# A change to a kernel

A Trainium2 kernel in raw Bass. Each change is traced through the code before it is run; then its result is given, and at the end why.

## The inputs

From the reference program:

~~~python
D_MODEL = 1024
BATCH = 1
SEQ = 128
DEPTH = 2
DEC_BATCH = 1
DEC_SEQ = 256
PAST_LEN = 128
GRID_W = 64
EPS = 1e-6
HEADS_A = 4
DK_A = 128
DV_A = 128
CONV_K = 5
CHUNK_A = 64
HEADS_B = 4
DK_B = 64
DV_B = 128
CHUNK_B = 64
HEADS_C = 8
KV_HEADS_C = 2
HEAD_DIM_C = 64
GROUP_C = HEADS_C // KV_HEADS_C
WINDOW = 128
Q_BLOCK = 128
ROPE_BASE = 10000.0
N_EXPERTS = 16
D_EXPERT = 512
EC_CAPACITY = 2
ADA_CHUNKS = 6
IN_SIZES = (
    HEADS_A * DK_A, HEADS_A * DK_A, HEADS_A * DV_A, HEADS_A * DV_A,
    HEADS_A, HEADS_A, HEADS_A, HEADS_A,
    HEADS_B * DK_B, HEADS_B * DK_B, HEADS_B * DV_B, HEADS_B * DV_B,
    HEADS_B, HEADS_B, HEADS_B, HEADS_B,
    HEADS_C * HEAD_DIM_C, KV_HEADS_C * HEAD_DIM_C, KV_HEADS_C * HEAD_DIM_C,
    D_MODEL, D_MODEL, D_MODEL,
)
N_IN = sum(IN_SIZES)
CONV_CH_A = 2 * HEADS_A * DK_A + HEADS_A * DV_A
kernel_name = "hybrid_diffusion_delta_mlstm_swa_ec_step"
~~~

The reference program's inputs, by name, type and shape:

~~~text
x_prompt: float32 [1, 128, 1024]
x_sample: float32 [1, 256, 1024]
cache_attn_k: float32 [1, 2, 128, 2, 64]
cache_attn_v: float32 [1, 2, 128, 2, 64]
state_delta: float32 [1, 2, 2, 4, 128, 128]
state_mlstm_c: float32 [1, 2, 2, 4, 64, 128]
state_mlstm_n: float32 [1, 2, 2, 4, 64]
state_mlstm_m: float32 [1, 2, 2, 4]
c: float32 [1, 1024]
c_ctx: float32 [1024]
ada_w: float32 [2, 1024, 6144]
ada_b: float32 [2, 6144]
norm1_g: float32 [2, 1024]
norm2_g: float32 [2, 1024]
w_in: float32 [2, 1024, 7456]
conv_qkv_a: float32 [2, 5, 1536]
delta_a_log: float32 [2, 2, 4]
delta_dt_bias: float32 [2, 2, 4]
delta_norm_g: float32 [2, 128]
mlstm_i_bias: float32 [2, 2, 4]
mlstm_f_bias: float32 [2, 2, 4]
mlstm_norm_g: float32 [2, 128]
attn_sink: float32 [2, 8]
w_branch_a: float32 [2, 512, 1024]
w_branch_b: float32 [2, 512, 1024]
w_branch_c: float32 [2, 512, 1024]
w_out: float32 [2, 1024, 1024]
w_router: float32 [2, 1024, 16]
w_expert_gate: float32 [2, 16, 1024, 512]
w_expert_up: float32 [2, 16, 1024, 512]
w_expert_down: float32 [2, 16, 512, 1024]
final_norm_g: float32 [1024]
~~~

## The kernel

This version passes the check below. Parts that the changes do not touch are left out, as marked.

~~~python
from contextlib import ExitStack
import concourse.bass as bass
from concourse import mybir
F32 = mybir.dt.float32
ALU = mybir.AluOpType
ACT = mybir.ActivationFunctionType
AX = mybir.AxisListType.X
D = 1024
KT = D // 128
SEQ, DSEQ, PAST = 128, 256, 128
N = SEQ + DSEQ
TILES = N // 128
GROUPS = ((0, 0, SEQ), (1, SEQ, N))
DEPTH = 2
EPS = 1e-6
H = 4
CH = 64
DKB, VA = 64, 132
CONV_K = 5
PADW = 2 + SEQ + 4 + DSEQ + 2
HC, DC = 8, 64
NE = 16
CAP_S, CAP_P = 2 * DSEQ // NE, 2 * SEQ // NE
ROWS = CAP_S + CAP_P
SLOT_E = 64
NEG = -1.0e30
ADA_BLOCKS = 6 * D // 512
C_QA, C_GATE_A, C_QB, C_VB, C_OB, C_GATE_B, C_QC, C_KC, C_G = 0, 2048, 2064, 2576, 3088, 3600, 3616, 4128, 4384
RING = 4
MIX_BLOCKS = 3 * 3 + 2
HEAD_BLOCKS = ADA_BLOCKS + 9
ADA_GROUPS = 3
PLAIN_BLOCKS = HEAD_BLOCKS + MIX_BLOCKS
LAYER_BLOCKS = PLAIN_BLOCKS + 3 * NE
Q_BLOCK = ADA_BLOCKS + 7 + 3
def loads_in_slot(last):
    return sum(8 if i == Q_BLOCK else 1 for i in range(last % RING, last + 1, RING))
E_UNROLL = 4
assert PLAIN_BLOCKS % RING == 0 and (3 * E_UNROLL) % RING == 0
BATCHES = ((0, 0, 0), (0, 1, 0), (1, 0, 1), (2, 0, 1), (2, 1, 1), (1, 1, 1))
NB = len(BATCHES)
LEVELS = (1, 2, 4, 8, 16, 32)
class Track:
    def __init__(self, sem, steps, base):
        self.sem, self.steps, self.made, self.base = sem, list(steps), 0, base
        self.per = len(self.steps)
        self.number = {s: i + 1 for i, s in enumerate(self.steps)}
        assert len(self.number) == self.per
    def at(self, l, step):
        return l * self.per + self.base + self.number[step]
    def before(self, l):
        return l * self.per + self.base
    def mark(self, step):
        assert self.steps[self.made % self.per] == step, (self.steps[self.made % self.per], step)
        self.made += 1
        return self.sem
    def looped(self, turns, body):
        self.made += (turns - 1) * body
# ... lines 59 to 100 left out
    where, cols, at = {}, [], 0
# ... lines 102 to 106 left out
def build_step(nc, args):
# ... lines 108 to 113 left out
    with ExitStack() as ctx:
        def sb(name, words):
            return ctx.enter_context(nc.sbuf_tensor(name, [128, words], F32))
        def sem(name):
            return ctx.enter_context(nc.semaphore(name))
        PS = ctx.enter_context(nc.psum_tensor("PS", [128, 8, 512], F32))
# ... lines 120 to 123 left out
        mod_b = sb("mod", 48 * 2)
# ... lines 125 to 130 left out
        ada_rows = sb("ada_rows", 512)
        small = sb("small", 1696)
        arena = sb("arena", 22304)
        xT = xT_b[:, :].rearrange("p (k n) -> p k n", k=KT)
        hT = hT_b[:, :].rearrange("p (k n) -> p k n", k=KT)
        mod = mod_b[:, :].rearrange("p (c v) -> p c v", v=2)
        def K(name):
            a, n = where[name]
            return const[:, a:a + n]
        def carve(base, at, *shape):
            n = 1
            for s in shape:
                n *= s
            assert at + n <= base.shape[1], (at, n)
            v = base[:, at:at + n]
            if len(shape) == 2:
                v = v.rearrange("p (a b) -> p a b", a=shape[0])
            if len(shape) == 3:
                v = v.rearrange("p (a b c) -> p a b c", a=shape[0], b=shape[1])
            if len(shape) == 4:
                v = v.rearrange("p (a b c d) -> p a b c d", a=shape[0], b=shape[1], c=shape[2])
            return v
        class Place:
            def __init__(self, base, at=0):
                self.base, self.at = base, at
            def __call__(self, *shape):
                n = 1
                for s in shape:
                    n *= s
                v = carve(self.base, self.at, *shape)
                self.at += n
                return v
        def over(ap, axis, n):
            shape = list(ap.shape)
            shape.insert(axis, n)
            return ap.unsqueeze(axis).broadcast_to(shape)
        P = Place(small)
# ... lines 168 to 206 left out
        A = Place(arena)
        yT = [A(H, N) for _ in range(3)]
        phase0 = A.at
        A = Place(arena, phase0)
        qkvT = A(3 * H, N)
        pads = A(4, PADW)
        acc = A(2, PADW - 4)
        states = A(2, 2, H, 128)
        S512 = [A(H, 128) for _ in range(15)]
        (G2, dec, dinc, dstr, vb, kbg, kd, Lm, LT, av, aT, X, XT, Wm, qd) = S512
        A = Place(arena, phase0 - 2 * H * N)
        Mb = [A(H, 128) for _ in range(5)]
        er = A(H, 128)
        uv, wT, vn, Sd = Mb[0:4]
        nrm = acc
        A = Place(arena, phase0)
        qkbT = A(4, N)
        kb_tok = A(TILES, 256)
        v_aug = A(TILES, H, VA)
# ... lines 226 to 233 left out
        A = Place(arena, phase0)
# ... lines 235 to 247 left out
        A = Place(arena, phase0 + KT * N)
# ... lines 249 to 251 left out
        A = Place(arena, 0)
# ... lines 253 to 263 left out
        A = Place(arena, e0 + NE // 2 * D)
# ... lines 265 to 271 left out
        rng = range
        steps = {
            "ring_used": [("block", i) for i in rng(LAYER_BLOCKS)],
            "pre_pe": ["rows", "x"], "pre_act": ["vec", "x"], "pre_dve": ["clear", "x"],
            "ada_pe": ["vec"] + [s for n in rng(3) for s in (("rows", n), ("tr", n))],
            "ada_act": ["vec", "rate"] + [("rows", n) for n in rng(3)], "ada_dve": [("mod", n) for n in rng(3)],
            "nrm_pe": ["ss0", "ss1"], "nrm_act": ["sq0", "sqrt0", "h0", "sq1", "sqrt1", "h1"],
            "nrm_dve": ["rstd0", "xn0", "rstd1", "xn1"],
            "gate_pe": ["proj", "cum"], "gate_act": ["exp", "ln", "ecum"], "gate_dve": ["biased", "lf", "args", "done"],
# ... lines 281 to 295 left out
               + [("s", b, 0), ("vn", b, 1)] + ([("vk", b + 1)] if b + 1 < NB else []) + [("s", b, 1)]
               + ([("qk", b + 1), ("la", b + 1)] if b + 1 < NB else [])],
            "delta_pool": [("m", b) for b in rng(NB)],
            "z_pe": [("z", j) for j in rng(4)] + ["ss"], "z_act": [("z", j) for j in rng(4)] + ["sq", "root"],
            "z_dve": ["root", ("y", 0)],
            "mp_pe": [("qk", j) for j in rng(4)] + [("kt", t) for t in rng(3)] + [("v", t) for t in rng(3)]
            + [("o", t) for t in rng(3)],
# ... lines 303 to 343 left out
        def base(name):
            return RING if name == "ring_used" else 7 if name.startswith("ex_") else 1
        T = {name: Track(sem(name), s, base(name)) for name, s in steps.items()}
# ... lines 347 to 354 left out
        final_stored = sem("final_stored")
        final_pe, final_act, final_dve = sem("final_pe"), sem("final_act"), sem("final_dve")
        apart = {e: sem(f"apart_{e}") for e in ("pe", "pool")}
        ADA_IN_BATCH = {1: 1, 3: 2}
        VEC_LOADS, STORES = 15, 13
        STATE_LOADS = 12
        def prime(eng, kind):
            for name in by_engine[kind]:
                eng.sem_inc(T[name].sem, base(name))
        done = {name: T[name].sem for name in T}
        def at(name, l, step):
            return T[name].at(l, step)
        def at_block(l, eg, i, back=0):
            return at("ring_used", l, ("block", i)) - 3 * back + eg * (3 * E_UNROLL)
        def at_expert(name, l, eg, step, back=0):
            per_expert = T[name].per // NE
            return at(name, l, step) - back * per_expert + eg * (E_UNROLL * per_expert)
        block = ctx.enter_context(nc.Block())
        @block.sync
        def _(sp):
            def load_block(l, i, src, e=None):
                sp.wait_ge(T["ring_used"].sem, l * LAYER_BLOCKS + 1 + i + (0 if e is None else e * 3))
                kt = src.shape[1]
                dst = ring[:, (i % RING) * KT * 512:(i % RING + 1) * KT * 512].rearrange("p (k n) -> p k n", k=kt)
                sp.dma_start(dst[:, :, 0:src.shape[2]], src).then_inc(slot_in[i % RING], 16)
            def rows(w, l, c0, c1):
                return w[ds(l, 1), :, c0:c1].rearrange("a (k p) n -> p (a k) n", p=128)
            sp.dma_start(const[:, :], consts).then_inc(start_in, 16)
# ... lines 383 to 389 left out
                def load_ada(i, n):
                    for b in range(4 * n, 4 * n + 4):
                        load_block(l, i + b % 4, rows(ada_w, l, 512 * b, 512 * b + 512))
                    return i + 4
                def load_merge(i, r, w):
                    load_block(l, i, rows(w, l, 0, D))
                    for h in range(2):
                        c0 = C_G + r * D + 512 * h
                        load_block(l, i + 1 + h, rows(w_in, l, c0, c0 + 512))
                    return i + 3
# ... lines 400 to 438 left out
                def load(dst, src, which=0, slow=False):
                    pool.sem_inc(apart["pool"], 1)
                    pool.dma_start(dst, src, allow_slow_non_contiguous=slow).then_inc((vec_in, state_in, stored)[which], 16)
                    count[which] += 1
                def bcast(dst, src):
                    load(dst, src.partition_broadcast(128) if len(src.shape) == 1 else src.broadcast_to([128] + list(src.shape[1:])))
# ... lines 445 to 511 left out
        def _(pe):
            mm = nc.tensor.matmul
            ident, ones = K("ident"), K("ones")
            def tr(out, in_, n=128):
                return nc.tensor.transpose(out, in_, ident[0:n, 0:n])
            def block_view(i, kt=KT):
                return ring[:, (i % RING) * KT * 512:(i % RING + 1) * KT * 512].rearrange("p (k n) -> p k n", k=kt)
            def landed(l, i, e=None):
                whole = loads_in_slot(LAYER_BLOCKS - RING + i % RING)
                pe.wait_ge(slot_in[i % RING], l * (16 * whole) + 16 * loads_in_slot(i)
                           + (0 if e is None else e * (48 // RING)))
            def used(i):
                return T["ring_used"].mark(("block", i))
            def channels(i, c, out):
                w = block_view(i)
                for k in range(KT):
                    ins = mm(out, w[:, k, 128 * c:128 * c + 128], hT[:, k, :], start=k == 0, stop=k == KT - 1)
                return ins
            def tokens(i, t, out, c0=0, c1=512):
                w = block_view(i)
                for k in range(KT):
                    ins = mm(out, hT[:, k, 128 * t:128 * t + 128], w[:, k, c0:c1], start=k == 0, stop=k == KT - 1)
                return ins
            def column_sums(l, which):
                pe.wait_ge(done["nrm_act"], at("nrm_act", l, f"sq{which}"))
                for k in range(KT):
                    ins = mm(PS[:, 5, 0:N], ones, norm_sq[:, k, :], start=k == 0, stop=k == KT - 1)
                ins.then_inc(T["nrm_pe"].mark(f"ss{which}"), 1)
            prime(pe, "pe")
            pe.wait_ge(start_in, 16 * 6)
            tr(PS[:, 7, 384:408], cond_rows[0:24, :], 24).then_inc(T["pre_pe"].mark("rows"), 1)
            pe.wait_ge(T["pre_act"].sem, T["pre_act"].at(0, "vec"))
            for k in range(KT):
                for t in range(TILES):
# ... lines 546 to 549 left out
            with pe.Fori(0, DEPTH) as l:
                blk = 0
                pe.wait_ge(vec_in, 16 * VEC_LOADS + l * (16 * VEC_LOADS))
                pe.wait_ge(T["cb_dve"].sem, T["cb_dve"].before(l))
                tr(PS[:, 6, 0:125], vec_row[0:125, :], 125).then_inc(T["ada_pe"].mark("vec"), 1)
                column_sums(l, 0)
                def ada_block(blk, n, bank, b):
                    landed(l, blk)
                    w = block_view(blk)
                    for k in range(KT):
                        for q in range(4):
                            ins = mm(PS[32 * q:32 * q + 2, bank, 128 * b:128 * b + 128], condT[:, 2 * k:2 * k + 2],
                                     w[:, k, 128 * q:128 * q + 128], start=k == 0, stop=k == KT - 1)
                    ins.then_inc(used(blk), 1)
                    if b == 3:
                        pe.drain().then_inc(T["ada_pe"].mark(("rows", n)), 1)
                    return blk + 1
                def ada_turn(n, bank):
                    pe.wait_ge(done["ada_act"], at("ada_act", l, ("rows", n)))
                    for b in range(4):
                        ins = tr(PS[:, bank, 128 * b:128 * b + 128], ada_rows[:, 128 * b:128 * b + 128])
                    ins.then_inc(T["ada_pe"].mark(("tr", n)), 1)
                for b in range(4):
                    blk = ada_block(blk, 0, 7, b)
                ada_turn(0, 7)
                pe.wait_ge(done["nrm_act"], at("nrm_act", l, "h0"))
                for t in range(TILES):
# ... lines 577 to 599 left out
                for j in range(8):
                    pe.wait_ge(done["conv_act"], at("conv_act", l, ("sq", j)))
                    mm(PS[:, j, 0:N], ones, (X if j % 2 else XT).rearrange("p h s -> p (h s)")[:, 0:N],
                       start=True, stop=True).then_inc(T["conv_pe"].mark(("ss", j)), 1)
                def heads_of(h):
                    return (2 * h, 2 * h + 1)
                def delta_row(b):
                    pe.wait_ge(done["delta_dve"], at("delta_dve", l, ("g2", b)))
                    mm(PS[:, 0, :], ones, G2.rearrange("p h s -> p (h s)"), start=True, stop=True)\
                        .then_inc(T["delta_pe"].mark(("row", b)), 1)
                def delta_tok(b):
                    t = BATCHES[b][0]
                    tok = slice(128 * t, 128 * t + 128)
                    for h in range(H):
                        tr(PS[:, 1, 128 * h:128 * h + 128], qkvT[:, 4 + h, tok])
                        ins = tr(PS[:, 2, 128 * h:128 * h + 128], qkvT[:, 8 + h, tok])
                    ins.then_inc(T["delta_pe"].mark(("tok", b)), 1)
                def delta_kk(b):
                    t = BATCHES[b][0]
                    tok = slice(128 * t, 128 * t + 128)
                    for h in range(H):
                        mm(PS[:, 3, 128 * h:128 * h + 128], qkvT[:, 4 + h, tok], qkvT[:, 4 + h, tok], start=True, stop=True)
                        ins = mm(PS[:, 4, 128 * h:128 * h + 128], qkvT[:, h, tok], qkvT[:, 4 + h, tok], start=True, stop=True)
                    ins.then_inc(T["delta_pe"].mark(("kk", b)), 1)
                pe.wait_ge(done["conv_dve"], at("conv_dve", l, ("unit", 7)))
                delta_row(0)
                delta_tok(0)
                delta_kk(0)
                for b, (t, d, g) in enumerate(BATCHES):
                    more = b + 1 < NB
                    pe.wait_ge(done["delta_dve"], at("delta_dve", l, ("la", b)))
                    for h in range(H):
                        ins = tr(PS[:, 5, 128 * h:128 * h + 128], Lm[:, h, :])
                    ins.then_inc(T["delta_pe"].mark(("lt", b)), 1)
                    pe.wait_ge(done["delta_pool"], at("delta_pool", l, ("m", b)))
                    for i in range(5):
                        for hf in range(2):
                            pe.wait_ge(done["delta_dve"], at("delta_dve", l, ("x0", b) if i == 0 else ("x", b, i - 1, hf)))
                            for n, h in enumerate(heads_of(hf)):
                                ins = mm(PS[:, 6 - hf, 128 * n:128 * n + 128], Mb[i][:, h, :], X[:, h, :], start=True, stop=True)
                            ins.then_inc(T["delta_pe"].mark(("w", b, i, hf)), 1)
                        if b in ADA_IN_BATCH and i < 4:
                            blk = ada_block(blk, ADA_IN_BATCH[b], 3, i)
                        for hf in range(2):
                            pe.wait_ge(done["delta_act"], at("delta_act", l, ("wc", b, i, hf)))
                            for n, h in enumerate(heads_of(hf)):
# ... lines 646 to 649 left out
                    for h in range(H):
                        ins = tr(PS[:, 5, 128 * h:128 * h + 128], av[:, h, :])
                    ins.then_inc(T["delta_pe"].mark(("at", b)), 1)
                    if b in ADA_IN_BATCH:
                        ada_turn(ADA_IN_BATCH[b], 3)
                    pe.wait_ge(done["delta_dve"], at("delta_dve", l, ("x", b, 4, 1)))
                    for h in range(H):
                        mm(PS[:, 1, 128 * h:128 * h + 128], XT[:, h, :], vb[:, h, :], start=True, stop=True)
                        ins = mm(PS[:, 2, 128 * h:128 * h + 128], kbg[:, h, :], XT[:, h, :], start=True, stop=True)
                    ins.then_inc(T["delta_pe"].mark(("uw", b)), 1)
                    pe.wait_ge(done["delta_act"], at("delta_act", l, ("wtc", b)))
                    pe.wait_ge(done["delta_dve"], at("delta_dve", l, ("u", b)))
                    if b == 2:
                        pe.wait_ge(state_in, 16 * 2 + l * (16 * STATE_LOADS))
                    for c in range(2):
                        cc = c if d == 0 else 1 - c
                        ch = slice(CH * cc, CH * cc + CH)
                        S = states[:, g, d]
                        if c:
                            pe.wait_ge(done["delta_dve"], at("delta_dve", l, ("s", b, 0)))
                        elif b:
                            pe.wait_ge(done["delta_dve"], at("delta_dve", l, ("s", b - 1, 1)))
                        for h in range(H):
                            ins = mm(PS[ch, 5, 128 * h:128 * h + 128], wT[:, h, ch], S[:, h, :], start=True, stop=True)
                        ins.then_inc(T["delta_pe"].mark(("ws", b, c)), 1)
                        if more and c == 0:
                            delta_row(b + 1)
                            delta_tok(b + 1)
                        if more and c == 1:
                            if b in ADA_IN_BATCH:
                                pe.wait_ge(done["ada_dve"], at("ada_dve", l, ("mod", ADA_IN_BATCH[b])))
                            delta_kk(b + 1)
                        pe.wait_ge(done["delta_dve"], at("delta_dve", l, ("vn", b, c)))
                        for h in range(H):
                            mm(PS[:, 6, CH * h:CH * h + CH], S[:, h, :], qd[:, h, ch], start=True, stop=False)
                            mm(PS[:, 6, CH * h:CH * h + CH], vn[ch, h, :], aT[ch, h, ch], start=False, stop=True)
                        for h in range(H):
                            ins = mm(PS[:, 7, 128 * h:128 * h + 128], kd[ch, h, :], vn[ch, h, :], start=True, stop=True)
                        ins.then_inc(T["delta_pe"].mark(("os", b, c)), 1)
                pe.wait_ge(done["delta_dve"], at("delta_dve", l, ("s", NB - 1, 1)))
                landed(l, blk)
                for j in range(4):
                    ins = channels(blk, j, PS[:, j, 0:N])
                    ins.then_inc(T["z_pe"].mark(("z", j)), 1)
                pe.drain().then_inc(used(blk), 1)
                blk += 1
                pe.wait_ge(done["z_act"], at("z_act", l, "sq"))
                for h in range(H):
                    ins = mm(PS[:, 4 + h, 0:N], ones, qkvT[:, 4 + h, :], start=True, stop=True)
                ins.then_inc(T["z_pe"].mark("ss"), 1)
                pe.wait_ge(done["z_dve"], at("z_dve", l, ("y", 0)))
                landed(l, blk)
                for j in range(4):
# ... lines 703 to 730 left out
                def gate_of_a(c):
                    if c % 4 == 0:
                        landed(l, merge_a + 1 + c // 4)
                    if c:
                        pe.wait_ge(done["ma_dve"], at("ma_dve", l, ("m", c - 1)))
                    channels(merge_a + 1 + c // 4, c % 4, PS[:, 7, 0:N]).then_inc(T["ma_pe"].mark(("g", c)), 1)
                def product_of_a(c):
                    if c == 0:
                        landed(l, merge_a)
                    pe.wait_ge(done["ma_act"], at("ma_act", l, ("sig", c)))
                    w = block_view(merge_a, 4)
                    for k in range(4):
                        ins = mm(PS[:, 7, 0:N], w[:, k, 128 * c:128 * c + 128], yT[0][:, k, :], start=k == 0, stop=k == 3)
                    ins.then_inc(T["ma_pe"].mark(("y", c)), 1)
                def mlstm_row(b):
                    pe.wait_ge(done["ml_dve"], at("ml_dve", l, ("g3", b)))
                    mm(PS[:, 0, :], ones, G3.rearrange("p h s -> p (h s)"), start=True, stop=True)\
                        .then_inc(T["ml_pe"].mark(("row", b)), 1)
                def mlstm_qk(b):
                    t, d, g = BATCHES[b]
                    if b:
                        pe.wait_ge(done["ml_dve"], at("ml_dve", l, ("c", b - 1, 1)))
                    for h in range(H):
                        q, j = h % 2, h // 2
                        rows_, tok = slice(64 * q, 64 * q + 64), slice(128 * t, 128 * t + 128)
                        ins = mm(PS[:, 1 + q, 128 * j:128 * j + 128], qkbT[rows_, j, tok], qkbT[rows_, 2 + j, tok],
                                 start=True, stop=True)
                    ins.then_inc(T["ml_pe"].mark(("qk", b)), 1)
# ... lines 759 to 848 left out
                def outputs_turned(t):
                    pe.wait_ge(done["at_dve"], at("at_dve", l, ("y", 2 * t + 1)))
                    for j in range(4):
                        ins = tr(PS[:, 7, 128 * j:128 * j + 128], yc_tok[:, 128 * j:128 * j + 128])
                    ins.then_inc(T["at_pe"].mark(("yt", t)), 1)
# ... lines 854 to 1013 left out
        def _(act):
            f = nc.scalar.activation
            flat = lambda v: v.rearrange("p h s -> p (h s)")
            def copy(out, in_):
                return f(out, in_, ACT.Copy)
            def ada_out(n, bank):
                act.wait_ge(done["ada_pe"], at("ada_pe", l, ("rows", n)))
                if n:
                    act.wait_ge(done["ada_pe"], at("ada_pe", l, ("tr", n - 1)))
                for q in range(4):
                    ins = copy(ada_rows[32 * q:32 * q + 2, :], PS[32 * q:32 * q + 2, bank, :])
                ins.then_inc(T["ada_act"].mark(("rows", n)), 1)
            def norm(l, which, sh, a):
                if which == 0:
                    act.wait_ge(T["cb_dve"].sem, T["cb_dve"].before(l))
                else:
                    act.wait_ge(done["mix_dve"], at("mix_dve", l, ("x", KT - 1)))
                    act.wait_ge(done["mix_pe"], at("mix_pe", l, ("o", KT - 1)))
                f(norm_sq, xT, ACT.Square).then_inc(T["nrm_act"].mark(f"sq{which}"), 1)
                act.wait_ge(done["nrm_pe"], at("nrm_pe", l, f"ss{which}"))
                f(rstd[:, :], PS[:, 5, 0:N], ACT.Sqrt, bias=EPS, scale=1.0 / D).then_inc(T["nrm_act"].mark(f"sqrt{which}"), 1)
                if which == 0:
                    ada_out(0, 7)
                act.wait_ge(done["nrm_dve"], at("nrm_dve", l, f"xn{which}"))
                act.wait_ge(done["ada_dve"], at("ada_dve", l, ("mod", which * 2)))
                for k in range(KT):
                    for g, a0, a1 in GROUPS:
                        n = 2 * (KT * which + k) + g
                        ins = f(hT[:, k, a0:a1], hT[:, k, a0:a1], ACT.Identity, bias=mod[:, sh + k, g:g + 1],
                                scale=affine[:, n:n + 1])
                ins.then_inc(T["nrm_act"].mark(f"h{which}"), 1)
            prime(act, "act")
            act.wait_ge(T["pre_pe"].sem, T["pre_pe"].at(0, "rows"))
            f(condT[:, :].rearrange("p (k v) -> p v k", v=2), PS[:, 7, 384:400].rearrange("p (v k) -> p v k", v=2), ACT.Silu)
            copy(fin_g[:, :], PS[:, 7, 400:408]).then_inc(T["pre_act"].mark("vec"), 1)
            act.wait_ge(T["pre_pe"].sem, T["pre_pe"].at(0, "x"))
            copy(xT[:, 0:4, :], PS[:, 0:4, 0:N]).then_inc(T["pre_act"].mark("x"), 1)
            act.wait_ge(T["pre_dve"].sem, T["pre_dve"].at(0, "x"))
            act.drain()
            with act.Fori(0, DEPTH) as l:
                act.wait_ge(done["ada_pe"], at("ada_pe", l, "vec"))
                copy(vecT[:, 0:125], PS[:, 6, 0:125]).then_inc(T["ada_act"].mark("vec"), 1)
                act.wait_ge(vec_in, 16 * VEC_LOADS + l * (16 * VEC_LOADS))
                f(neg_rate, a_log_b, ACT.Exp).then_inc(T["ada_act"].mark("rate"), 1)
                norm(l, 0, 0, 0)
                act.wait_ge(done["gate_dve"], at("gate_dve", l, "biased"))
# ... lines 1060 to 1068 left out
                for j in range(13):
                    if j < 12:
# ... lines 1071 to 1073 left out
                        copy(pads[:, j % 4, 2:2 + SEQ], PS[:, j % 4, 0:SEQ])
                        copy(pads[:, j % 4, 6 + SEQ:6 + N], PS[:, j % 4, SEQ:N]).then_inc(T["conv_act"].mark(("pad", j)), 1)
                    if j:
                        act.wait_ge(done["conv_dve"], at("conv_dve", l, ("conv", j - 1)))
# ... lines 1078 to 1081 left out
                for j in range(8):
                    if j >= 2:
                        act.wait_ge(done["conv_pe"], at("conv_pe", l, ("ss", j - 2)))
                    f((X if j % 2 else XT).rearrange("p h s -> p (h s)")[:, 0:N], qkvT[:, j, :], ACT.Square)\
                        .then_inc(T["conv_act"].mark(("sq", j)), 1)
                for j in range(8):
                    act.wait_ge(done["conv_pe"], at("conv_pe", l, ("ss", j)))
                    if j == 0:
                        act.wait_ge(done["conv_dve"], at("conv_dve", l, ("conv", 11)))
                    if j >= 2:
                        act.wait_ge(done["conv_dve"], at("conv_dve", l, ("unit", j - 2)))
                    s = 128.0 if j < 4 else 1.0
                    f(nrm[:, j % 2, 0:N], PS[:, j, 0:N], ACT.Sqrt, bias=EPS * s, scale=s).then_inc(T["conv_act"].mark(("root", j)), 1)
                def delta_decay(b):
                    act.wait_ge(done["delta_dve"], at("delta_dve", l, ("d", b)))
                    f(flat(er), PS[:, 0, :], ACT.Exp).then_inc(T["delta_act"].mark(("er", b)), 1)
                    f(flat(dec), flat(dec), ACT.Exp, scale=-1.0).then_inc(T["delta_act"].mark(("dec", b)), 1)
                delta_decay(0)
                for b in range(NB):
                    act.wait_ge(done["delta_pe"], at("delta_pe", l, ("lt", b)))
                    copy(flat(LT), PS[:, 5, :]).then_inc(T["delta_act"].mark(("ltc", b)), 1)
                    for i in range(5):
                        for hf in range(2):
                            act.wait_ge(done["delta_pe"], at("delta_pe", l, ("w", b, i, hf)))
                            copy(flat(Wm)[:, 256 * hf:256 * hf + 256], PS[:, 6 - hf, 0:256])\
                                .then_inc(T["delta_act"].mark(("wc", b, i, hf)), 1)
                    if b in ADA_IN_BATCH:
                        ada_out(ADA_IN_BATCH[b], 3)
                    act.wait_ge(done["delta_pe"], at("delta_pe", l, ("at", b)))
                    copy(flat(aT), PS[:, 5, :]).then_inc(T["delta_act"].mark(("atc", b)), 1)
                    act.wait_ge(done["delta_pe"], at("delta_pe", l, ("uw", b)))
                    copy(flat(wT), PS[:, 2, :]).then_inc(T["delta_act"].mark(("wtc", b)), 1)
                    if b + 1 < NB:
                        delta_decay(b + 1)
                for j in range(4):
                    act.wait_ge(done["z_pe"], at("z_pe", l, ("z", j)))
                    f(qkvT[:, j, :], PS[:, j, 0:N], ACT.Silu).then_inc(T["z_act"].mark(("z", j)), 1)
                f(qkvT[:, 4:8, :], yT[0], ACT.Square).then_inc(T["z_act"].mark("sq"), 1)
                act.wait_ge(done["z_pe"], at("z_pe", l, "ss"))
                f(qkvT[:, 4:8, :], PS[:, 4:8, 0:N], ACT.Sqrt, bias=EPS, scale=1.0 / 128).then_inc(T["z_act"].mark("root"), 1)
                for j in range(4):
                    act.wait_ge(done["mp_pe"], at("mp_pe", l, ("qk", j)))
# ... lines 1124 to 1128 left out
                def mlstm_exps(b):
                    act.wait_ge(done["ml_dve"], at("ml_dve", l, ("args", b)))
                    f(exps_b[:, b % 2], args_b, ACT.Exp).then_inc(T["ml_act"].mark(("ex", b)), 1)
                    f(flat(Em), flat(Em), ACT.Exp).then_inc(T["ml_act"].mark(("E", b)), 1)
                def gate_of_a(c):
                    act.wait_ge(done["ma_pe"], at("ma_pe", l, ("g", c)))
                    f(sig_a, PS[:, 7, 0:N], ACT.Sigmoid).then_inc(T["ma_act"].mark(("sig", c)), 1)
                mlstm_exps(0)
                gate_of_a(0)
                for b in range(NB):
                    act.wait_ge(done["ml_pe"], at("ml_pe", l, ("pt", b)))
                    copy(flat(PTm), PS[:, 2, :]).then_inc(T["ml_act"].mark(("ptc", b)), 1)
                    if b + 1 < NB:
                        mlstm_exps(b + 1)
                    gate_of_a(b + 1)
                gate_of_a(KT - 1)
                act.wait_ge(done["ml_dve"], at("ml_dve", l, "ss"))
                f(stab[:, 0:12], stab[:, 0:12], ACT.Sqrt, bias=EPS, scale=1.0 / 128).then_inc(T["ml_act"].mark("root"), 1)
                for t in range(TILES):
                    act.wait_ge(done["ml_pe"], at("ml_pe", l, ("yt", t)))
# ... lines 1149 to 1153 left out
                act.wait_ge(done["ap_pe"], at("ap_pe", l, "k"))
                copy(kcT, PS[:, 4, 0:N]).then_inc(T["ap_act"].mark("k"), 1)
                act.wait_ge(done["ap_pe"], at("ap_pe", l, "ckT"))
                copy(ckT, PS[:, 0, 0:PAST]).then_inc(T["ap_act"].mark("ckT"), 1)
                def exponentials(u):
                    keys = SEQ if u // 2 == 0 else PAST + DSEQ
                    act.wait_ge(done["at_dve"], at("at_dve", l, ("mx", u)))
                    for j in range(4):
                        f(prob[:, u % 2, j, 0:keys], prob[:, u % 2, j, 0:keys], ACT.Exp, bias=nmax[:, u % 2, j:j + 1],
                          accum_out=sums[:, u % 2, j:j + 1])
                    f(esink[:, u % 2, :], esink[:, u % 2, :], ACT.Exp).then_inc(T["at_act"].mark(("e", u)), 1)
                def outputs_turned(t):
                    act.wait_ge(done["at_pe"], at("at_pe", l, ("yt", t)))
                    copy(yT[2][:, :, 128 * t:128 * t + 128], PS[:, 7, :].rearrange("p (j s) -> p j s", j=4))\
                        .then_inc(T["at_act"].mark(("yt", t)), 1)
# ... lines 1169 to 1218 left out
        def _(v):
            V = nc.vector
            TT, TS, STT, RED = V.tensor_tensor, V.tensor_scalar, V.scalar_tensor_tensor, V.tensor_reduce
            flat = lambda a: a.rearrange("p h s -> p (h s)")
            def heads(bank):
                return PS[:, bank, :].rearrange("p (h s) -> p h s", h=H)
            def norm(l, which):
                v.wait_ge(done["nrm_act"], at("nrm_act", l, f"sqrt{which}"))
                V.reciprocal(rstd[:, :], rstd[:, :]).then_inc(T["nrm_dve"].mark(f"rstd{which}"), 1)
                v.drain()
                TT(hT, xT, over(rstd[:, :], 1, KT), ALU.mult).then_inc(T["nrm_dve"].mark(f"xn{which}"), 1)
# ... lines 1230 to 1236 left out
            with v.Fori(0, DEPTH) as l:
                V.memset(pads, 0.0)
                norm(l, 0)
                def ada_mod(n, bank):
                    v.wait_ge(done["ada_pe"], at("ada_pe", l, ("tr", n)))
                    out = mod[:, 16 * n:16 * n + 16, :].rearrange("p (b q) v -> p b q v", q=4)
                    src = PS[:, bank, :].rearrange("p (b q r) -> p b q r", b=4, q=4)[:, :, :, 0:2]
                    for g in range(2):
                        ins = TT(out[:, :, :, g], src[:, :, :, g],
                                 vecT[:, 16 * n:16 * n + 16].rearrange("p (b q) -> p b q", q=4), ALU.add)
                    if n == 1:
                        ins.then_inc(T["ada_dve"].mark(("mod", n)), 1)
                        return
                    v.drain()
                    m = n // 2
                    STT(affine[:, 16 * m:16 * m + 16].rearrange("p (k v) -> p k v", v=2),
                        mod[:, 24 * m + 8:24 * m + 16, :], 1.0, over(vecT[:, 48 + 8 * m:56 + 8 * m], 2, 2),
                        ALU.add, ALU.mult).then_inc(T["ada_dve"].mark(("mod", n)), 1)
# ... lines 1255 to 1305 left out
                D_ = T["delta_dve"]
                def delta_g2(b):
                    t, d, g = BATCHES[b]
                    TT(G2, over(K(f"tri{d}"), 1, H), over(g_lf[:, t, d, 0:H], 2, 128), ALU.mult).then_inc(D_.mark(("g2", b)), 1)
                def delta_d(b):
                    t, d, g = BATCHES[b]
                    v.wait_ge(done["delta_pe"], at("delta_pe", l, ("row", b)))
                    for h in range(H):
                        ins = TS(dec[:, h, :], PS[:, 0, 128 * h:128 * h + 128], cum[:, t, d, h:h + 1], 0.0, ALU.subtract, ALU.max)
                    ins.then_inc(D_.mark(("d", b)), 1)
                def delta_vk(b):
                    t, d, g = BATCHES[b]
                    v.wait_ge(done["delta_pe"], at("delta_pe", l, ("tok", b)))
                    TT(vb, heads(2), over(beta[:, t, 4 * d:4 * d + 4], 2, 128), ALU.mult)
                    TT(kbg, heads(1), over(kbg_f[:, t, d, :], 2, 128), ALU.mult).then_inc(D_.mark(("vk", b)), 1)
# ... lines 1321 to 1341 left out
                for b, (t, d, g) in enumerate(BATCHES):
# ... lines 1343 to 1357 left out
                            TT(XT[:, two], XT[:, two], y[:, 1], ALU.subtract).then_inc(D_.mark(("x", b, i, hf)), 1)
                    v.wait_ge(done["delta_pe"], at("delta_pe", l, ("uw", b)))
                    V.tensor_copy(flat(uv), PS[:, 1, :]).then_inc(D_.mark(("u", b)), 1)
                    if b in ADA_IN_BATCH:
                        ada_mod(ADA_IN_BATCH[b], 3)
                    if more:
                        delta_g2(b + 1)
                    v.drain()
                    if b == 2:
                        v.wait_ge(state_in, 16 * 2 + l * (16 * STATE_LOADS))
                    for c in range(2):
                        cc = c if d == 0 else 1 - c
                        ch = slice(CH * cc, CH * cc + CH)
                        S = states[:, g, d]
# ... lines 1372 to 1387 left out
                    if more:
                        delta_la(b + 1)
                v.wait_ge(done["z_act"], at("z_act", l, "root"))
                V.reciprocal(qkvT[:, 4:8, :], qkvT[:, 4:8, :]).then_inc(T["z_dve"].mark("root"), 1)
                TS(yT[0], yT[0], vecT[:, 124:125], None, ALU.mult)
                v.drain()
                TT(yT[0], yT[0], qkvT[:, 4:8, :], ALU.mult)
                v.drain()
                TT(yT[0], yT[0], qkvT[:, 0:4, :], ALU.mult).then_inc(T["z_dve"].mark(("y", 0)), 1)
                v.drain()
                V.memset(v_aug[:, :, :, 128:129], 1.0)
                V.memset(m_state[:, 0], 0.0)
# ... lines 1400 to 1409 left out
                D_ = T["ml_dve"]
                def gate_rows(b):
                    t, d, g = BATCHES[b]
                    TT(G3, over(K("ident"), 1, H), over(gates[:, t, 16 + 4 * d:20 + 4 * d], 2, 128), ALU.mult)
                    TT(g3b, over(K(f"tri{d}"), 1, H), over(g_lf[:, t, d, H:2 * H], 2, 128), ALU.mult)
                    v.drain()
                    TT(G3, G3, g3b, ALU.subtract).then_inc(D_.mark(("g3", b)), 1)
# ... lines 1417 to 1452 left out
                def product_of_a(c):
                    v.wait_ge(done["ma_pe"], at("ma_pe", l, ("y", c)))
                    v.wait_ge(done["ma_act"], at("ma_act", l, ("sig", c)))
                    TT(mixT[:, c, :], PS[:, 7, 0:N], sig_a, ALU.mult).then_inc(T["ma_dve"].mark(("m", c)), 1)
                gate_rows(0)
                front(0)
                for b, (t, d, g) in enumerate(BATCHES):
# ... lines 1460 to 1478 left out
                    for c in range(2):
                        v.wait_ge(done["ml_pe"], at("ml_pe", l, ("up", b, c)))
                        C_ = Cst[:, g, d, :, 0:129]
# ... lines 1482 to 1611 left out
                for t in range(TILES):
# ... lines 1613 to 1615 left out
                    R = PS[:, 0:4, :].rearrange("p n (e s) -> p (n e) s", s=128)
# ... lines 1617 to 1682 left out
_INS = ["x_prompt", "x_sample", "cache_attn_k", "cache_attn_v", "state_delta", "state_mlstm_c", "state_mlstm_n",
# ... lines 1684 to 1687 left out
_OUTS = [(1, SEQ, D), (1, DSEQ, D), (1, DEPTH, SEQ, 2, DC), (1, DEPTH, SEQ, 2, DC), (1, DEPTH, 2, H, 128, 128),
         (1, DEPTH, 2, H, DKB, 128), (1, DEPTH, 2, H, DKB), (1, DEPTH, 2, H)]
def kernel(**inputs):
# ... lines 1691 to 1696 left out
    for name in _INS:
        a = _np.ascontiguousarray(inputs[name])
        arrays[f"in_{name}_dram"] = a
        args.append(nc.dram_tensor(f"in_{name}_dram", a.shape, _mybir.dt.from_np(a.dtype), kind="ExternalInput").ap())
    a = const_columns()[0]
    arrays["in_consts_dram"] = a
    args.append(nc.dram_tensor("in_consts_dram", a.shape, F32, kind="ExternalInput").ap())
    for i, shape in enumerate(_OUTS):
        args.append(nc.dram_tensor(f"out_{i}_dram", shape, F32, kind="ExternalOutput").ap())
# ... lines 1706 to 1709 left out
~~~

## The check

Each version is built for the chip and then run in the instruction-level simulator with its race detector on. The run must end, and the outputs must be finite and agree with the reference within bounds. A version can fail by a data race, a semaphore race, a deadlock, NaN or inf, wrong values, a read of memory that it has not written, or a refusal by the build. The simulator fills memory that was never written with NaN and refuses most reads of bytes that still belong to an earlier tile.

## Change 1, to the kernel above

~~~diff
--- before.py
+++ after.py
@@ -209,6 +209,7 @@
         phase0 = A.at
         A = Place(arena, phase0)
         qkvT = A(3 * H, N)
+        pads_at = arena[:, A.at:A.at + 4 * PADW]
         pads = A(4, PADW)
         acc = A(2, PADW - 4)
         states = A(2, 2, H, 128)
@@ -219,6 +220,7 @@
         er = A(H, 128)
         uv, wT, vn, Sd = Mb[0:4]
         nrm = acc
+        silu_z = carve(pads_at, 0, H, N)
         A = Place(arena, phase0)
         qkbT = A(4, N)
         kb_tok = A(TILES, 256)
@@ -273,8 +275,8 @@
         steps = {
             "ring_used": [("block", i) for i in rng(LAYER_BLOCKS)],
             "pre_pe": ["rows", "x"], "pre_act": ["vec", "x"], "pre_dve": ["clear", "x"],
-            "ada_pe": ["vec"] + [s for n in rng(3) for s in (("rows", n), ("tr", n))],
-            "ada_act": ["vec", "rate"] + [("rows", n) for n in rng(3)], "ada_dve": [("mod", n) for n in rng(3)],
+            "ada_pe": ["vec"] + [s for n in rng(3) for s in [("rows", n, b) for b in rng(4)] + [("tr", n)]],
+            "ada_act": ["vec", "rate"] + [("rows", n, b) for n in rng(3) for b in rng(4)], "ada_dve": [("mod", n) for n in rng(3)],
             "nrm_pe": ["ss0", "ss1"], "nrm_act": ["sq0", "sqrt0", "h0", "sq1", "sqrt1", "h1"],
             "nrm_dve": ["rstd0", "xn0", "rstd1", "xn1"],
             "gate_pe": ["proj", "cum"], "gate_act": ["exp", "ln", "ecum"], "gate_dve": ["biased", "lf", "args", "done"],
@@ -296,7 +298,7 @@
                + [("s", b, 0), ("vn", b, 1)] + ([("vk", b + 1)] if b + 1 < NB else []) + [("s", b, 1)]
                + ([("qk", b + 1), ("la", b + 1)] if b + 1 < NB else [])],
             "delta_pool": [("m", b) for b in rng(NB)],
-            "z_pe": [("z", j) for j in rng(4)] + ["ss"], "z_act": [("z", j) for j in rng(4)] + ["sq", "root"],
+            "z_pe": [("z", j) for j in (0, 1, 2, 3)] + ["ss"], "z_act": [("z", j) for j in (0, 1, 2, 3)] + ["sq", "root"],
             "z_dve": ["root", ("y", 0)],
             "mp_pe": [("qk", j) for j in rng(4)] + [("kt", t) for t in rng(3)] + [("v", t) for t in rng(3)]
             + [("o", t) for t in rng(3)],
@@ -355,7 +357,10 @@
         final_stored = sem("final_stored")
         final_pe, final_act, final_dve = sem("final_pe"), sem("final_act"), sem("final_dve")
         apart = {e: sem(f"apart_{e}") for e in ("pe", "pool")}
-        ADA_IN_BATCH = {1: 1, 3: 2}
+        EARLY_ADA = {1: (1, 1), 2: (1, 3), 3: (2, 1), 4: (2, 3)}
+        LATE_ADA = {0: (1, 0), 1: (1, 2), 2: (2, 0), 3: (2, 2)}
+        EARLY_Z, LATE_Z = {5: 1}, {4: 0, 5: 2}
+        ADA_TURN = {2: 1, 4: 2}
         VEC_LOADS, STORES = 15, 13
         STATE_LOADS = 12
         def prime(eng, kind):
@@ -561,16 +566,15 @@
                             ins = mm(PS[32 * q:32 * q + 2, bank, 128 * b:128 * b + 128], condT[:, 2 * k:2 * k + 2],
                                      w[:, k, 128 * q:128 * q + 128], start=k == 0, stop=k == KT - 1)
                     ins.then_inc(used(blk), 1)
-                    if b == 3:
-                        pe.drain().then_inc(T["ada_pe"].mark(("rows", n)), 1)
+                    pe.drain().then_inc(T["ada_pe"].mark(("rows", n, b)), 1)
                     return blk + 1
                 def ada_turn(n, bank):
-                    pe.wait_ge(done["ada_act"], at("ada_act", l, ("rows", n)))
+                    pe.wait_ge(done["ada_act"], at("ada_act", l, ("rows", n, 3)))
                     for b in range(4):
                         ins = tr(PS[:, bank, 128 * b:128 * b + 128], ada_rows[:, 128 * b:128 * b + 128])
                     ins.then_inc(T["ada_pe"].mark(("tr", n)), 1)
                 for b in range(4):
-                    blk = ada_block(blk, 0, 7, b)
+                    blk = ada_block(blk, 0, b, b)
                 ada_turn(0, 7)
                 pe.wait_ge(done["nrm_act"], at("nrm_act", l, "h0"))
                 for t in range(TILES):
@@ -621,16 +625,31 @@
                         mm(PS[:, 3, 128 * h:128 * h + 128], qkvT[:, 4 + h, tok], qkvT[:, 4 + h, tok], start=True, stop=True)
                         ins = mm(PS[:, 4, 128 * h:128 * h + 128], qkvT[:, h, tok], qkvT[:, 4 + h, tok], start=True, stop=True)
                     ins.then_inc(T["delta_pe"].mark(("kk", b)), 1)
+                def z_channels(j, bank):
+                    landed(l, blk)
+                    channels(blk, j, PS[:, bank, 0:N]).then_inc(T["z_pe"].mark(("z", j)), 1)
                 pe.wait_ge(done["conv_dve"], at("conv_dve", l, ("unit", 7)))
                 delta_row(0)
                 delta_tok(0)
                 delta_kk(0)
                 for b, (t, d, g) in enumerate(BATCHES):
                     more = b + 1 < NB
+                    if b in EARLY_ADA:
+                        blk = ada_block(blk, EARLY_ADA[b][0], 5, EARLY_ADA[b][1])
+                        pe.wait_ge(done["ada_act"], at("ada_act", l, ("rows", *EARLY_ADA[b])))
+                    if b in EARLY_Z:
+                        z_channels(EARLY_Z[b], 5)
+                        pe.wait_ge(done["z_act"], at("z_act", l, ("z", EARLY_Z[b])))
                     pe.wait_ge(done["delta_dve"], at("delta_dve", l, ("la", b)))
                     for h in range(H):
                         ins = tr(PS[:, 5, 128 * h:128 * h + 128], Lm[:, h, :])
                     ins.then_inc(T["delta_pe"].mark(("lt", b)), 1)
+                    if b in ADA_TURN:
+                        ada_turn(ADA_TURN[b], 4)
+                    if b in LATE_ADA:
+                        blk = ada_block(blk, LATE_ADA[b][0], 3, LATE_ADA[b][1])
+                    if b in LATE_Z:
+                        z_channels(LATE_Z[b], 3)
                     pe.wait_ge(done["delta_pool"], at("delta_pool", l, ("m", b)))
                     for i in range(5):
                         for hf in range(2):
@@ -638,8 +657,6 @@
                             for n, h in enumerate(heads_of(hf)):
                                 ins = mm(PS[:, 6 - hf, 128 * n:128 * n + 128], Mb[i][:, h, :], X[:, h, :], start=True, stop=True)
                             ins.then_inc(T["delta_pe"].mark(("w", b, i, hf)), 1)
-                        if b in ADA_IN_BATCH and i < 4:
-                            blk = ada_block(blk, ADA_IN_BATCH[b], 3, i)
                         for hf in range(2):
                             pe.wait_ge(done["delta_act"], at("delta_act", l, ("wc", b, i, hf)))
                             for n, h in enumerate(heads_of(hf)):
@@ -650,8 +667,6 @@
                     for h in range(H):
                         ins = tr(PS[:, 5, 128 * h:128 * h + 128], av[:, h, :])
                     ins.then_inc(T["delta_pe"].mark(("at", b)), 1)
-                    if b in ADA_IN_BATCH:
-                        ada_turn(ADA_IN_BATCH[b], 3)
                     pe.wait_ge(done["delta_dve"], at("delta_dve", l, ("x", b, 4, 1)))
                     for h in range(H):
                         mm(PS[:, 1, 128 * h:128 * h + 128], XT[:, h, :], vb[:, h, :], start=True, stop=True)
@@ -676,8 +691,12 @@
                             delta_row(b + 1)
                             delta_tok(b + 1)
                         if more and c == 1:
-                            if b in ADA_IN_BATCH:
-                                pe.wait_ge(done["ada_dve"], at("ada_dve", l, ("mod", ADA_IN_BATCH[b])))
+                            if b in LATE_ADA:
+                                pe.wait_ge(done["ada_act"], at("ada_act", l, ("rows", *LATE_ADA[b])))
+                            if b in LATE_Z:
+                                pe.wait_ge(done["z_act"], at("z_act", l, ("z", LATE_Z[b])))
+                            if b in ADA_TURN:
+                                pe.wait_ge(done["ada_dve"], at("ada_dve", l, ("mod", ADA_TURN[b])))
                             delta_kk(b + 1)
                         pe.wait_ge(done["delta_dve"], at("delta_dve", l, ("vn", b, c)))
                         for h in range(H):
@@ -686,11 +705,7 @@
                         for h in range(H):
                             ins = mm(PS[:, 7, 128 * h:128 * h + 128], kd[ch, h, :], vn[ch, h, :], start=True, stop=True)
                         ins.then_inc(T["delta_pe"].mark(("os", b, c)), 1)
-                pe.wait_ge(done["delta_dve"], at("delta_dve", l, ("s", NB - 1, 1)))
-                landed(l, blk)
-                for j in range(4):
-                    ins = channels(blk, j, PS[:, j, 0:N])
-                    ins.then_inc(T["z_pe"].mark(("z", j)), 1)
+                z_channels(3, 4)
                 pe.drain().then_inc(used(blk), 1)
                 blk += 1
                 pe.wait_ge(done["z_act"], at("z_act", l, "sq"))
@@ -1016,13 +1031,14 @@
             flat = lambda v: v.rearrange("p h s -> p (h s)")
             def copy(out, in_):
                 return f(out, in_, ACT.Copy)
-            def ada_out(n, bank):
-                act.wait_ge(done["ada_pe"], at("ada_pe", l, ("rows", n)))
-                if n:
+            def ada_out(n, b, bank):
+                act.wait_ge(done["ada_pe"], at("ada_pe", l, ("rows", n, b)))
+                if n and b == 0:
                     act.wait_ge(done["ada_pe"], at("ada_pe", l, ("tr", n - 1)))
                 for q in range(4):
-                    ins = copy(ada_rows[32 * q:32 * q + 2, :], PS[32 * q:32 * q + 2, bank, :])
-                ins.then_inc(T["ada_act"].mark(("rows", n)), 1)
+                    ins = copy(ada_rows[32 * q:32 * q + 2, 128 * b:128 * b + 128],
+                               PS[32 * q:32 * q + 2, bank, 128 * b:128 * b + 128])
+                ins.then_inc(T["ada_act"].mark(("rows", n, b)), 1)
             def norm(l, which, sh, a):
                 if which == 0:
                     act.wait_ge(T["cb_dve"].sem, T["cb_dve"].before(l))
@@ -1033,7 +1049,8 @@
                 act.wait_ge(done["nrm_pe"], at("nrm_pe", l, f"ss{which}"))
                 f(rstd[:, :], PS[:, 5, 0:N], ACT.Sqrt, bias=EPS, scale=1.0 / D).then_inc(T["nrm_act"].mark(f"sqrt{which}"), 1)
                 if which == 0:
-                    ada_out(0, 7)
+                    for b in range(4):
+                        ada_out(0, b, b)
                 act.wait_ge(done["nrm_dve"], at("nrm_dve", l, f"xn{which}"))
                 act.wait_ge(done["ada_dve"], at("ada_dve", l, ("mod", which * 2)))
                 for k in range(KT):
@@ -1096,26 +1113,34 @@
                     act.wait_ge(done["delta_dve"], at("delta_dve", l, ("d", b)))
                     f(flat(er), PS[:, 0, :], ACT.Exp).then_inc(T["delta_act"].mark(("er", b)), 1)
                     f(flat(dec), flat(dec), ACT.Exp, scale=-1.0).then_inc(T["delta_act"].mark(("dec", b)), 1)
+                def z_out(j, bank):
+                    act.wait_ge(done["z_pe"], at("z_pe", l, ("z", j)))
+                    f(silu_z[:, j, :], PS[:, bank, 0:N], ACT.Silu).then_inc(T["z_act"].mark(("z", j)), 1)
                 delta_decay(0)
                 for b in range(NB):
+                    if b in EARLY_ADA:
+                        ada_out(*EARLY_ADA[b], 5)
+                    if b in EARLY_Z:
+                        z_out(EARLY_Z[b], 5)
                     act.wait_ge(done["delta_pe"], at("delta_pe", l, ("lt", b)))
                     copy(flat(LT), PS[:, 5, :]).then_inc(T["delta_act"].mark(("ltc", b)), 1)
+                    if b in LATE_ADA:
+                        ada_out(*LATE_ADA[b], 3)
+                    if b in LATE_Z:
+                        z_out(LATE_Z[b], 3)
                     for i in range(5):
                         for hf in range(2):
                             act.wait_ge(done["delta_pe"], at("delta_pe", l, ("w", b, i, hf)))
                             copy(flat(Wm)[:, 256 * hf:256 * hf + 256], PS[:, 6 - hf, 0:256])\
                                 .then_inc(T["delta_act"].mark(("wc", b, i, hf)), 1)
-                    if b in ADA_IN_BATCH:
-                        ada_out(ADA_IN_BATCH[b], 3)
                     act.wait_ge(done["delta_pe"], at("delta_pe", l, ("at", b)))
                     copy(flat(aT), PS[:, 5, :]).then_inc(T["delta_act"].mark(("atc", b)), 1)
                     act.wait_ge(done["delta_pe"], at("delta_pe", l, ("uw", b)))
                     copy(flat(wT), PS[:, 2, :]).then_inc(T["delta_act"].mark(("wtc", b)), 1)
                     if b + 1 < NB:
                         delta_decay(b + 1)
-                for j in range(4):
-                    act.wait_ge(done["z_pe"], at("z_pe", l, ("z", j)))
-                    f(qkvT[:, j, :], PS[:, j, 0:N], ACT.Silu).then_inc(T["z_act"].mark(("z", j)), 1)
+                z_out(3, 4)
+                act.wait_ge(done["delta_dve"], at("delta_dve", l, ("s", NB - 1, 1)))
                 f(qkvT[:, 4:8, :], yT[0], ACT.Square).then_inc(T["z_act"].mark("sq"), 1)
                 act.wait_ge(done["z_pe"], at("z_pe", l, "ss"))
                 f(qkvT[:, 4:8, :], PS[:, 4:8, 0:N], ACT.Sqrt, bias=EPS, scale=1.0 / 128).then_inc(T["z_act"].mark("root"), 1)
@@ -1358,8 +1383,8 @@
                             TT(XT[:, two], XT[:, two], y[:, 1], ALU.subtract).then_inc(D_.mark(("x", b, i, hf)), 1)
                     v.wait_ge(done["delta_pe"], at("delta_pe", l, ("uw", b)))
                     V.tensor_copy(flat(uv), PS[:, 1, :]).then_inc(D_.mark(("u", b)), 1)
-                    if b in ADA_IN_BATCH:
-                        ada_mod(ADA_IN_BATCH[b], 3)
+                    if b in ADA_TURN:
+                        ada_mod(ADA_TURN[b], 4)
                     if more:
                         delta_g2(b + 1)
                     v.drain()
@@ -1393,7 +1418,7 @@
                 v.drain()
                 TT(yT[0], yT[0], qkvT[:, 4:8, :], ALU.mult)
                 v.drain()
-                TT(yT[0], yT[0], qkvT[:, 0:4, :], ALU.mult).then_inc(T["z_dve"].mark(("y", 0)), 1)
+                TT(yT[0], yT[0], silu_z, ALU.mult).then_inc(T["z_dve"].mark(("y", 0)), 1)
                 v.drain()
                 V.memset(v_aug[:, :, :, 128:129], 1.0)
                 V.memset(m_state[:, 0], 0.0)
~~~

### Trace

1. The hunks in order.
- `pads_at`: an arena view over the 4·PADW = 1568 words of `pads`.
- `silu_z`: 4·384 = 1536 words carved from `pads_at`.
- `ada_pe`, `ada_act`: a `("rows", n, b)` step per block instead of per group.
- `z_pe`, `z_act`: the same lists, spelled out.
- EARLY_ADA, LATE_ADA, EARLY_Z, LATE_Z, ADA_TURN replace ADA_IN_BATCH.
- PE `ada_block` drains and marks each block; `ada_turn` waits on `("rows", n, 3)`; group 0 goes to banks 0 to 3.
- PE batch head: early work in bank 5, turn in bank 4, late work in bank 3.
- PE: old `ada_block` and `ada_turn` calls on bank 3 removed.
- PE: three waits before `delta_kk(b + 1)`.
- PE tail: `z_channels(3, 4)`; the wait on `("s", NB - 1, 1)` removed.
- ACT `ada_out` per block; `z_out` into `silu_z`; the `("s", 5, 1)` wait moved to ACT.
- DVE `ada_mod` on bank 4 in batches 2 and 4; the last product reads `silu_z`.

2. Mark order. PE issues LATE b0 (1,0), EARLY b1 (1,1), LATE b1 (1,2), EARLY b2 (1,3), turn 1, LATE b2 (2,0), EARLY b3 (2,1), LATE b3 (2,2), EARLY b4 (2,3), turn 2. This matches `ada_pe`, and ACT copies in the same order. The z order is 0 (late b4), 1 (early b5), 2 (late b5), 3 (tail) on both engines. The `mark` assertion holds. `blk` advances eight times before b4's `z_channels`, so all four z calls see the z block, and `used(blk)` follows the last. `carve` asserts 1536 ≤ 1568.

3. Group 0 in banks 0 to 3. Block b writes bank b, columns 128b onward; ACT reads bank b after `("rows", 0, b)`, which follows a drain, while PE writes bank b+1. Earlier readers of banks 0 to 3: in layer 0 the `pre` copies, and `column_sums` waits on `sq0`, which ACT issues after `pre_dve "x"` and `act.drain()`. In layer 1 PE waits on `cb_dve.before(l)`; the previous layer's last readers are left out. Later PE writers wait on `h0`, after the copies. The four q matmuls set `start` in different quadrants, which the Trainium skill, PSUM — Partial Sum Buffer, calls independent.

4. Cycle? ACT b: `ada_out` early needs PE's `rows`, issued at the head of b with only `landed` in front. PE then waits on that copy; ACT reaches it after `delta_decay(b)`, which needs DVE `("d", b)`, which needs PE `("row", b)` from batch b−1. `ada_out(2, 0)` waits on `("tr", 1)`, issued earlier in b2. The waits before `delta_kk(b + 1)` name ACT steps ahead of `wc` and DVE `mod`, issued after `("u", b)`. The ring: each ada block is released at its own end. No cycle appears.

5. Bank 5, early. PE writes it at the head of b after `("os", b−1, 1)`, which waited on `("vn", b−1, 1)`; the steps list and `ws` suggest that this step consumes the `ws` result, its body being left out. ACT's `atc` read of bank 5 precedes `wtc`, on which PE waited. The `lt` transpose follows `pe.wait_ge(done["ada_act"], ...EARLY_ADA[b])` or the `z_act` wait. Both sides are ordered.

6. Banks 3 and 4 after `lt`. `delta_kk(b)` fills both; PE waits on `("la", b)`, and the printed list puts `("qk", b + 1), ("la", b + 1)` last, so DVE's reads appear finished. The body of `delta_la` is left out. The old code wrote bank 3 in this window; bank 4 is new. Does the i loop use bank 3 or 4? The second half of that loop (lines 646 to 649) and the DVE `y` view are left out. The turn result stays in bank 4 until `ada_mod(.., 4)` after `("u", b)`; `delta_kk(b + 1)` waits on `mod`. ACT's bank 3 reads in batches 0 to 4 are covered by the LATE waits, that of batch 5 by PE's later wait on `z_act` `"sq"`.

7. `ada_rows`. Turn 1 in b2 reads it after `("rows", 1, 3)`; ACT overwrites columns 0:128 after `("tr", 1)`, and later blocks follow in ACT's queue. Block (1,0) waits on `("tr", 0)`. Closed.

8. Tail. `z_channels(3, 4)` writes bank 4 with the PE wait gone. Its last readers are `delta_la(5)`, covered by `("la", 5)`, and `ada_mod(2, 4)`, covered before `delta_kk(5)`. The `ss` matmuls write banks 4 to 7 after `sq`; ACT issues `sq` after `z_out(3, 4)` and `("s", 5, 1)`, so DVE's reads of banks 6 and 7 and its writes of `yT[0]` are done. The Square overwrites `qkvT[:, 4:8]`; PE's last reads are `delta_kk(5)`, long acknowledged. `ss` writes bank 4 after `sq`, whose increment comes from an instruction queued behind the Silu that reads bank 4, on a strict FIFO queue. Bank 7 is read by ACT's `root` only after `ss`.

9. `silu_z` against `pads`. The first write is `z_out(0, 3)` in b4; the conv reads of `pads` by DVE lie before `("conv", 11)`, on which ACT waited. DVE reads `silu_z` after waiting on `z_act "root"`, which follows all four Silu writes. The region ends before `acc`, so `nrm` is untouched; `Mb` and `er` sit below `phase0`.

10. Next layer's padding. `silu_z` fills the zero gaps of `pads`. `V.memset(pads, 0.0)` stands inside `v.Fori`, at the head of each layer, and later phases reuse that arena range anyway, so the gaps are restored. The memset follows the whole previous layer on DVE, including the wait on `root`.

11. Table sets. Silu now runs among Copy and Exp on ACT. The Trainium skill, ScalarE: Activation LUTs, states that a compiler pass puts a load before every activation that needs one; only time is affected.

12. Semaphores. `ada_pe` gets the ring increment on the matmul and its own on the drain, one each; `ada_pe.per` is 1 + 3·5 = 16 and `ada_act.per` is 14, with `at` computed from them. `landed` is repeated at the same value, which is harmless. Each track has one incrementing engine. Left-out waits on `"vec"` or `"rate"` keep valid keys; a left-out use of ADA_IN_BATCH is not shown.

13. Stale bits. Every z and ada group opens with `start=k == 0` in its bank; no other group is open in bank 3 or 5 at that time. Block (1,2) in bank 3 writes only columns 256:384, and ACT reads exactly those.

14. Weighing. No printed line gives a fault. The riskiest new access is the turn into bank 4 after `lt`, closed in front by `pe.wait_ge(done["delta_dve"], at("delta_dve", l, ("la", b)))` and behind by the `("mod", ADA_TURN[b])` wait; it depends on left-out lines not touching bank 4. Should it fail, a bank 4 race is the likeliest form. The forecast is a pass.

Verdict before the run: it passes the check (chance of passing: 66 in 100).

### Result

The version passed the check.

## Why change 1 passed

A near version failed with a data race:

~~~text
PsumBankConflict: PSUM bank conflict (core 0): Activation READ(PS) and the earlier PE WRITE(PS) both use PSUM bank 7, partitions 0-31, and nothing orders them: the earlier instruction is PE instruction #71 and engine Activation is only synchronized with PE instructions through #66.
Prior Instruction I-933 :  PE Matmult out=[dt.float32@PS_set+3712:[[4096, 2], [1, 128]]] in=[dt.float32@ring_set+4608:[[16384, 128], [1, 128]], dt.float32@condT_set+2:[[16, 128], [1, 2]]] start_tensor_calc=False stop_tensor_calc=False tile_size=(128, 32) tile_position=(0, 0) 
[cut]
~~~

From that version to this one:

~~~diff
--- before.py
+++ after.py
@@ -575,5 +575,5 @@
                     ins.then_inc(T["ada_pe"].mark(("tr", n)), 1)
                 for b in range(4):
-                    blk = ada_block(blk, 0, 7, b)
+                    blk = ada_block(blk, 0, b, b)
                 ada_turn(0, 7)
                 pe.wait_ge(done["nrm_act"], at("nrm_act", l, "h0"))
@@ -1051,5 +1051,5 @@
                 if which == 0:
                     for b in range(4):
-                        ada_out(0, b, 7)
+                        ada_out(0, b, b)
                 act.wait_ge(done["nrm_dve"], at("nrm_dve", l, f"xn{which}"))
                 act.wait_ge(done["ada_dve"], at("ada_dve", l, ("mod", which * 2)))
~~~

The riskiest spot was group 0 of the ada rows. The change makes ACT's `ada_out` wait per block, on `("rows", n, b)`, while PE runs straight on into block b+1 with no wait on ACT. Before the change, all four blocks could share bank 7, because ACT waited on one mark after the drain at `b == 3`. With per-block marks, `ada_block(blk, 0, b, b)` and `ada_out(0, b, b)` keep it right: PE writes bank b+1 while ACT reads bank b.

The near version kept bank 7 for all four blocks. Its message names a PE matmul with output `[[4096, 2], [1, 128]]` at offset 3712 = 7·512 + 128, with `condT` as an input and tile position (0, 0): block 1, quadrant 0. ACT was synchronized only through #66, and the write is #71. The input `condT_set+2` marks `k` = 1, so #71 is the fifth matmul of block 1 and #66 closes block 0. The ACT instruction is cut from the message, but the ACT read of bank 7 that waits on block 0's mark alone is `ada_out(0, 0, 7)`, reading columns 0:128 of the same partitions.

The deciding rule is in the Trainium skill, PSUM — Partial Sum Buffer: two engines on one bank and quadrant collide even at different columns, raising an error and corrupting reads. The message applies the same rule. In the batch loop the early and late blocks are closed by PE's waits on `ada_act`. The pass comes from the simulator; a chip was not run.

The trace in hindsight. The forecast was right. Step 3 decided it: ACT reads bank b while PE writes bank b+1. Step 14 ranked the turn into bank 4 as the riskiest access, while the near run points at group 0. One clause of step 12 is wrong as written: the increment on the matmul goes to `ring_used`, and in `ada_block` only the drain increments `ada_pe`. 1568, 1536, 16 and 14 recount correctly. Steps 3, 5 and 6 rested partly on left-out lines: the earlier readers of banks 0 to 3 in layer 1, the `vn` body, `delta_la` and the second half of the i loop. The pass settles, for the simulator, that these leave banks 3, 4 and 5 without an unordered access and that no leftover use of `ADA_IN_BATCH` stops the build.

To carry over. When one hand-off mark is split into per-block marks, check which PSUM bank and quadrant the producer writes next while the consumer reads the block just released; different columns of one bank do not separate two engines.
